# A change to a kernel

A Trainium2 kernel in raw Bass. Each change is traced through the code before it is run; then its result is given, and at the end why.

## The inputs

From the reference program:

~~~python
D_MODEL = 1024
BATCH = 1
SEQ = 512
DEPTH = 2
DEC_BATCH = 8
DEC_SEQ = 8
PAST_LEN = 1024
PAGE_SIZE = 128
HEAD_DIM = 64
POOL_WINDOWS = (2, 4, 8, 16)
POOL_GROUP = D_MODEL // 16
POOL_WIDTH = POOL_GROUP * len(POOL_WINDOWS)
POOL_BUF = max(POOL_WINDOWS) - 1
ATT_WIDTH = 3 * D_MODEL // 8
ATT_HEADS = ATT_WIDTH // HEAD_DIM
DILATED_GROUPS = ((128, 1), (512, 4), (2048, 16))
ATT_BUF = max(w for w, _ in DILATED_GROUPS)
ROPE_DIM = HEAD_DIM // 4
ROPE_THETA = 500000.0
NEG_INF = -1e30
RWKV_WIDTH = 3 * D_MODEL // 8
RWKV_HEADS = RWKV_WIDTH // HEAD_DIM
DECAY_LORA = 64
ICLR_LORA = 64
GATE_LORA = 128
RWKV_PROJ = 3 * RWKV_WIDTH + DECAY_LORA + ICLR_LORA + GATE_LORA
GN_EPS = HEAD_DIM * 1e-5
MIX_WIDTH = POOL_WIDTH + ATT_WIDTH + RWKV_WIDTH
IN_WIDTH = POOL_WIDTH + 3 * ATT_WIDTH + RWKV_PROJ
N_KEYS = 128
N_EXPERTS = N_KEYS * N_KEYS
PEER_HEADS = 8
PEER_TOPK = 16
PEER_QDIM = 256
PEER_BLOCK = 128
RMS_EPS = 1e-6
~~~

The reference program's inputs, by name, type and shape:

~~~text
x_prompt: float32 [1, 512, 1024]
x_sample: float32 [8, 8, 1024]
state_pool: float32 [2, 8, 15, 256]
cache_k: float32 [2, 8, 1024, 6, 64]
cache_v: float32 [2, 8, 1024, 6, 64]
state_shift: float32 [2, 8, 1408]
state_wkv: float32 [2, 8, 6, 64, 64]
norm1_g: float32 [2, 1024]
norm2_g: float32 [2, 1024]
final_g: float32 [1024]
w_in: float32 [2, 1024, 2816]
w_out: float32 [2, 1024, 1024]
pool_w: float32 [2, 4, 64, 64]
pool_scale: float32 [2, 256]
rwkv_mu: float32 [2, 1408]
rwkv_w0: float32 [2, 384]
rwkv_w_up: float32 [2, 64, 384]
rwkv_a0: float32 [2, 384]
rwkv_a_up: float32 [2, 64, 384]
rwkv_g_up: float32 [2, 128, 384]
rwkv_k_k: float32 [2, 384]
rwkv_k_a: float32 [2, 384]
rwkv_r_k: float32 [2, 6, 64]
rwkv_ln_w: float32 [2, 384]
rwkv_ln_b: float32 [2, 384]
peer_wq: float32 [2, 1024, 2048]
peer_subkeys: float32 [2, 8, 2, 128, 128]
peer_u: float32 [2, 16384, 1024]
peer_v: float32 [2, 16384, 1024]
~~~

## The kernel

This version passes the check below. Parts that the changes do not touch are left out, as marked.

~~~python
from contextlib import ExitStack, contextmanager
from collections import namedtuple
import numpy as np
import concourse.bass as bass
from concourse import mybir
F32 = mybir.dt.float32
F32R = mybir.dt.float32r
U32 = mybir.dt.uint32
BF16 = mybir.dt.bfloat16
ALU = mybir.AluOpType
ACT = mybir.ActivationFunctionType
X = mybir.AxisListType.X
P = 128
LAYERS = 2
D = 1024
KD = D // P
TP_, TS_ = 512, 64
T = TP_ + TS_
# ... lines 19 to 37 left out
PH, TOPK = 8, 16
NKEY = 128
CANDIDATES = [(0, 1, 16), (1, 4, 8), (4, 8, 4), (8, 16, 1)]
NCAND = sum((hi - lo) * width for lo, hi, width in CANDIDATES)
NB_Q = 16
TPAD = NT * P
EG = 2
# ... lines 45 to 51 stand in the diff
    while True:
        yield n
        n += 1
_serial = _count()
class Parts:
# ... lines 57 to 86 left out
def norm_transpose(nc, m, gain, head=None):
    with ExitStack() as ctx:
# ... lines 89 to 95 left out
        with stage(nc, "squares", "eps_added", "rooted", "dve_step", "scaled", "turned", "gained", "hi",
                   "lo", "w_in", "w_hi", "u_in") as (block, s):
            if head is not None:
                @block.sync
                def _(sp):
                    sp.dma_start(head.w[:], m.dram.peer_wq[m.l, 0:2].rearrange("b p k c -> p b k c")
                                 ).then_inc(s.w_in, 16)
                    sp.dma_start(m.u_raw0[:], m.dram.peer_uT[m.l, 0]).then_inc(s.u_in, 16)
                    sp.wait_ge(s.u_in, 16)
                @block.gpsimd
                def _(pool):
                    for j in range(2):
                        pool.wait_ge(s.w_hi, j + 1)
                        nc.gpsimd.tensor_tensor(head.w_lo[0][:, j], head.w[:, j], head.w_hi[0][:, j].bitcast(F32),
                                                ALU.subtract)
            @block.scalar
            def _(act):
# ... lines 113 to 120 left out
                for n in range(2 * NT):
                    i, r, k = n // 2, ROWS[n // 2], 4 * (n % 2)
                    act.wait_ge(s.gained, n + 1)
                    nc.scalar.activation(m.x_hi[:, k:k + 4, i * P:i * P + r], xg[:, n % 2, :, 0:r],
                                         ACT.Copy).then_inc(s.hi, 1)
                    if head is not None and n in (2, 5):
                        j = n // 3
                        act.wait_ge(s.w_in, 16)
                        nc.scalar.activation(head.w_hi[0][:, j], head.w[:, j], ACT.Copy).then_inc(s.w_hi, 1)
            @block.vector
            def _(dve):
# ... lines 132 to 141 left out
                def low(n):
                    i, r, k = n // 2, ROWS[n // 2], 4 * (n % 2)
                    dve.wait_ge(s.hi, n + 1)
                    nc.vector.tensor_tensor(m.x_lo[:, k:k + 4, i * P:i * P + r], xg[:, n % 2, :, 0:r],
                                            m.x_hi[:, k:k + 4, i * P:i * P + r].bitcast(F32), ALU.subtract
                                            ).then_inc(s.lo, 1)
                for n in range(2 * NT):
# ... lines 149 to 155 left out
                    if n:
                        low(n - 1)
                low(2 * NT - 1)
# ... lines 159 to 170 left out
def three_passes(nc, out, w_hi, w_lo, x_hi, x_lo, first, last):
    nc.tensor.matmul(out, w_lo, x_hi, start=first, stop=False)
    nc.tensor.matmul(out, w_hi, x_lo, start=False, stop=False)
    return nc.tensor.matmul(out, w_hi, x_hi, start=False, stop=last)
def project(nc, m, w, blocks, out):
    odd = blocks % 2
    with ExitStack() as ctx:
        wb = ctx.enter_context(sbuf(nc, "proj_w", [P, 2, KD, P], F32))
        w_hi = ctx.enter_context(sbuf(nc, "proj_w_hi", [P, 2, KD, P], F32R))
        w_lo = ctx.enter_context(sbuf(nc, "proj_w_lo", [P, 2, KD, P], F32R))
        ps = ctx.enter_context(psum(nc, "proj_ps", [P, 4, 512], F32))
        with stage(nc, "even_in", "odd_in", "hi", "lo", "made", "copied_lo", "copied_hi") as (block, s):
            landed = (s.even_in, s.odd_in)
            @block.sync
            def _(sp):
# ... lines 186 to 190 left out
                with sp.Fori(0, blocks // 2 - 1) as i:
# ... lines 192 to 196 left out
            def _(pe):
                def body(i, first, js=(0, 1)):
                    for j in js:
                        pe.wait_ge(s.lo, i * 2 + (j + 1))
                        for half in range(2):
# ... lines 202 to 204 left out
                            for k in range(KD):
                                ins = three_passes(nc, ps[:, 2 * j + half, 0:HALF], w_hi[:, j, k, :], w_lo[:, j, k, :],
                                                   m.x_hi[:, k, t], m.x_lo[:, k, t], k == 0, k == KD - 1)
                            ins.then_inc(s.made, 1)
                body(0, True)
                with pe.Fori(1, blocks // 2) as i:
# ... lines 211 to 214 left out
            def _(act):
                def split(i, j, first=False):
                    act.wait_ge(landed[j], i * 16 + 16)
                    if not first:
                        act.wait_ge(s.made, i * 4 + (2 * j - 2))
                    nc.scalar.activation(w_hi[:, j], wb[:, j], ACT.Copy).then_inc(s.hi, 1)
                def copy(i, j):
                    act.wait_ge(s.made, i * 4 + (2 * j + 1))
                    nc.scalar.activation(out[:, bass.ds(i * 2 + j, 1), 0:HALF],
                                         ps[:, 2 * j:2 * j + 1, 0:HALF], ACT.Copy).then_inc(s.copied_lo, 1)
                split(0, 0, True)
                split(0, 1, True)
                with act.Fori(0, blocks // 2 - 1) as i:
# ... lines 228 to 237 left out
            def _(dve):
                def split(i, j):
                    dve.wait_ge(s.hi, i * 2 + (j + 1))
                    nc.vector.tensor_tensor(w_lo[:, j], wb[:, j], w_hi[:, j].bitcast(F32),
                                            ALU.subtract).then_inc(s.lo, 1)
                def copy(i, j):
                    dve.wait_ge(s.made, i * 4 + (2 * j + 2))
# ... lines 245 to 248 left out
                with dve.Fori(0, blocks // 2 - 1) as i:
# ... lines 250 to 258 left out
def rotate(nc, m):
    with ExitStack() as ctx:
# ... lines 261 to 263 left out
        with stage(nc, "swapped", "mixed", "dve_step", "v_turned", "v_copied") as (block, s):
# ... lines 265 to 295 left out
            def _(act):
                for i, r in enumerate(ROWS):
                    act.wait_ge(s.v_turned, i + 1)
                    nc.scalar.activation(m.v_tok[0:r, i, :], vps[0:r, i % 2, 0:PAIRS * P], ACT.Copy).then_inc(s.v_copied, 1)
class Pooling:
# ... lines 301 to 312 left out
    def load(self, sp, s):
        m = self.m
        sp.dma_start(self.xs[:, :, :, 0:POOL_BUF].rearrange("p a b r -> p (a b) r"),
                     m.dram.state_pool[m.l]).then_inc(s.pool_in, 16)
        sp.dma_start(self.scale[:], m.dram.pool_scale[m.l]).then_inc(s.pool_in, 16)
        sp.dma_start(self.inv[:], m.dram.c_pool_inv).then_inc(s.pool_in, 16)
        sp.wait_ge(s.pool_zeroed, 1)
        for a in range(2):
            for o in range(2):
                sp.dma_start(self.w[64 * o:64 * o + 64, a, 64 * o:64 * o + 64],
                             m.dram.pool_w[m.l, 2 * a + o]).then_inc(s.pool_in, 16)
        sp.dma_start(m.dram.p_pool[m.l], m.proj[:, 0:2, TP_ - POOL_BUF:TP_]).then_inc(s.pool_stored, 16)
    def store(self, sp, s):
        m = self.m
        sp.wait_ge(s.pool_filled, 1)
        sp.dma_start(m.dram.s_pool[m.l], self.xs[:, :, :, STEPS:self.WS].rearrange("p a b r -> p (a b) r")
                     ).then_inc(s.pool_stored, 16)
        sp.wait_ge(s.pool_stored, 32)
    def means(self, pool, s):
# ... lines 332 to 359 left out
        nc.gpsimd.tensor_tensor(diff[:], diff[:], m.proj[:, 0:2, :], ALU.subtract).then_inc(s.pool_differed, 1)
# ... lines 361 to 366 left out
    def collect(self, act, s, out):
        act.wait_ge(s.pool_in, 112)
        for n in range(4):
            a, half = n // 2, n % 2
            act.wait_ge(s.pool_mapped, n + 1)
            self.nc.scalar.activation(self.m.mixed[:, a, half * HALF:(half + 1) * HALF], out(n), ACT.Copy,
                                      scale=self.scale[:, a:a + 1])
def attend_prompt(nc, m):
    units = [(qt, h) for qt in range(4) for h in range(HEADS)]
    with ExitStack() as ctx:
# ... lines 377 to 384 left out
        with stage(nc, "counts_in", "scored", "maxed", "expd", "normed", "turned", "turned_in", "valued",
# ... lines 386 to 422 left out
            def _(act):
# ... lines 424 to 431 left out
                for u, (qt, h) in enumerate(units):
# ... lines 433 to 437 left out
                    nc.scalar.activation(pt[:, u % 2, 0:qt + 1, :], t_ps[:, u % 2, 0:qt + 1, :],
                                         ACT.Copy).then_inc(s.turned_in, 1)
# ... lines 440 to 473 left out
def attend_sample(nc, m):
# ... lines 475 to 478 left out
    with ExitStack() as ctx:
# ... lines 480 to 498 left out
        with stage(nc, "counts_in", "k_in0", "k_in1", "v_in0", "v_in1", "q_in", "scored", "maxed", "expd", "turned",
# ... lines 500 to 503 left out
            def _(sp):
# ... lines 505 to 516 left out
                for b in range(REQ):
# ... lines 518 to 522 left out
                    if b == 0:
                        pooling.load(sp, s)
                pooling.store(sp, s)
# ... lines 526 to 567 left out
            def _(act):
# ... lines 569 to 576 left out
                for b in range(REQ):
# ... lines 578 to 581 left out
                    nc.scalar.activation(pt[0:TS_, NKB, :], t_ps[0:TS_, NKB, :], ACT.Copy).then_inc(s.turned_in, 1)
# ... lines 583 to 632 left out
def rwkv_prepare(nc, m, r):
    rw = m.proj_rw[:]
    halves = [(c, half, slice(half * HALF, (half + 1) * HALF)) for c in range(PAIRS) for half in range(2)]
    with ExitStack() as ctx:
# ... lines 637 to 648 left out
        with stage(nc, "loaded", "shifted", "stored", "dve_step", "act_step", "gates_in", "w_up", "w_read",
# ... lines 650 to 691 left out
            def _(act):
                nc.scalar.activation(last_p[:], rw[:, :, TP_ - 1:TP_], ACT.Copy).then_inc(s.lasts, 1)
                nc.scalar.activation(last_s[:], rw[:, :, TP_ + STEPS - 1:T:STEPS], ACT.Copy).then_inc(s.lasts, 1)
# ... lines 695 to 706 left out
                for n, (c, half, t) in enumerate(halves):
                    nc.scalar.activation(r.g[:, c, t], ps[:, n, 0:HALF], ACT.Copy).then_inc(s.g_read, 1)
# ... lines 709 to 718 left out
            def _(pool):
                nc.gpsimd.memset(r.state[:], 0.0)
                for c in range(PAIRS):
                    pool.wait_ge(s.lengths, c + 1)
                    nc.gpsimd.tensor_tensor(r.kk[:, c, :], r.kk[:, c, :], sq[:, c, :], ALU.mult).then_inc(s.unit, 1)
            @block.vector
            def _(dve):
# ... lines 726 to 730 left out
                def shift_mix(lo, hi, out):
                    nc.vector.tensor_tensor(diff[:, lo:hi, 1:TP_], rw[:, lo:hi, 0:TP_ - 1], rw[:, lo:hi, 1:TP_],
                                            ALU.subtract)
                    nc.vector.tensor_scalar(diff[:, lo:hi, 0:1], rw[:, lo:hi, 0:1], -1.0, None, ALU.mult)
                    nc.vector.tensor_tensor(split(diff, lo, hi)[:, :, :, 1:STEPS],
                                            split(rw, lo, hi)[:, :, :, 0:STEPS - 1],
                                            split(rw, lo, hi)[:, :, :, 1:STEPS], ALU.subtract)
                    st.link(nc.vector.tensor_tensor(split(diff, lo, hi)[:, :, :, 0], shift[:, lo:hi],
                                                    split(rw, lo, hi)[:, :, :, 0], ALU.subtract))
# ... lines 740 to 758 left out
                nc.vector.tensor_tensor(r.prev[:], r.cum[:], r.ld[:], ALU.subtract)
                for lo, hi, n, w in ((0, TP_, NCH, CH), (TP_, T, REQ, STEPS)):
                    for c in range(PAIRS):
                        cum = r.cum[:, c, lo:hi].rearrange("p (n w) -> p n w", n=n)
                        ins = nc.vector.tensor_tensor(r.end[:, c, lo:hi].rearrange("p (n w) -> p n w", n=n),
                                                      cum[:, :, w - 1:w].to_broadcast([P, n, w]), cum, ALU.subtract)
# ... lines 765 to 780 left out
                for c in range(PAIRS):
                    dve.wait_ge(s.unit, c + 1)
# ... lines 783 to 787 left out
def rwkv_tile(nc, m, r, tile, w, masks, chunks):
# ... lines 789 to 795 left out
    with ExitStack() as ctx:
# ... lines 797 to 816 left out
        names = ["staged", "v_staged", "turned", "turned_in", "gram", "gram_in", "powers", "powers_in", "folded",
                 "added", "bv_made", "bv_in", "uv_made", "uv_act", "uv_dve", "u_made", "u_in", "vx_in", "o_made",
# ... lines 819 to 823 left out
        with stage(nc, *names) as (block, s):
            @block.vector
            def _(dve):
# ... lines 827 to 856 left out
                if not sample:
                    for n in range(chunks):
# ... lines 859 to 861 left out
                        nc.vector.tensor_tensor(heads(u), heads(uv),
                                                ps[q, 0:2, 0:PAIRS * HD].rearrange("p a (c i) -> p c a i", c=PAIRS),
                                                ALU.add).then_inc(s.u_in, 1)
# ... lines 865 to 873 left out
                else:
                    own = m.own_req[:, :].unsqueeze(2).to_broadcast([w, REQ, HD])
                    def request_u(h):
# ... lines 877 to 884 left out
                        nc.vector.tensor_tensor(vx[:, p], tok[:, 3, h * HD:(h + 1) * HD].unsqueeze(1)
                                                .to_broadcast([w, REQ, HD]), own, ALU.mult).then_inc(s.u_in, 1)
# ... lines 887 to 909 left out
            def _(act):
                def copy(out, src):
                    return nc.scalar.activation(out, src, ACT.Copy)
# ... lines 913 to 936 left out
            def _(pe):
# ... lines 938 to 987 left out
                if not sample:
                    for n in range(chunks):
# ... lines 990 to 1001 left out
                        pe.wait_ge(s.u_in, n + 1)
# ... lines 1003 to 1010 left out
                else:
# ... lines 1012 to 1021 left out
                    for h in range(HEADS):
# ... lines 1023 to 1026 left out
                        pe.wait_ge(s.u_in, h + 1)
# ... lines 1028 to 1094 left out
def rwkv(nc, m):
    with ExitStack() as ctx:
# ... lines 1097 to 1108 left out
        with nc.Fori(0, TP_ // P) as i:
# ... lines 1110 to 1112 left out
def mix_out(nc, m):
    with ExitStack() as ctx:
        w = ctx.enter_context(sbuf(nc, "out_w", [P, KD, D], F32))
        w_hi = ctx.enter_context(sbuf(nc, "out_w_hi", [P, KD, D], F32R))
# ... lines 1117 to 1120 left out
        with stage(nc, "loaded0", "loaded1", "hi", "lo", "made", "added") as (block, s):
# ... lines 1122 to 1128 left out
            def _(act):
                for k in range(KD):
                    nc.scalar.activation(x_hi[:, k], m.mixed[:, k], ACT.Copy)
                    act.wait_ge(loaded[k // 4], 16)
                    nc.scalar.activation(w_hi[:, k], w[:, k], ACT.Copy).then_inc(s.hi, 1)
            @block.tensor
            def _(pe):
                def products(n, k):
                    i, half, rows = n // 2, n % 2, ROWS[n // 2]
                    t, c = slice(i * P, i * P + rows), slice(half * 512, (half + 1) * 512)
                    return three_passes(nc, ps[0:rows, n % 8, :], x_hi[:, k, t], x_lo[:, k, t],
                                        w_hi[:, k, c], w_lo[:, k, c], k == 0, k == KD - 1)
                for k in range(KD):
                    pe.wait_ge(s.lo, k + 1)
                    for n in range(8):
                        ins = products(n, k)
                        if k == KD - 1:
                            ins.then_inc(s.made, 1)
                for n in range(8, 2 * NT):
# ... lines 1148 to 1150 left out
                    ins.then_inc(s.made, 1)
            @block.vector
            def _(dve):
                for k in range(KD):
                    dve.wait_ge(s.hi, k + 1)
                    nc.vector.tensor_tensor(x_lo[:, k], m.mixed[:, k], x_hi[:, k].bitcast(F32), ALU.subtract)
                    nc.vector.tensor_tensor(w_lo[:, k], w[:, k], w_hi[:, k].bitcast(F32),
                                            ALU.subtract).then_inc(s.lo, 1)
                for n in range(2 * NT):
                    i, half, rows = n // 2, n % 2, ROWS[n // 2]
                    dve.wait_ge(s.made, n + 1)
# ... lines 1162 to 1193 left out
def find_slots(nc, L, r, par, free):
# ... lines 1195 to 1200 left out
    L(nc.vector.tensor_scalar(a, r.shiftedf[:, 0], 1.0, 0.0, ALU.subtract, ALU.max))
# ... lines 1202 to 1209 left out
    L(nc.vector.tensor_tensor(r.slot[:, 1], pf, start, ALU.subtract))
# ... lines 1211 to 1215 left out
def route(nc, m, r, i1T, i2T, gT):
    with ExitStack() as ctx:
# ... lines 1218 to 1234 left out
        r.out = sb("rt_out", [P, 3, NT, PH, TOPK])
        gs = sb("rt_gs", [P, 2, NT * PH])
        hst = sb("rt_h", [P, 2, EG, T])
# ... lines 1238 to 1241 left out
        names = ["w_in", "keys_in", "w_hi", "w_lo", "made", "q_in", "scored", "sc_in", "found", "hot", "eq_read", "picked",
                 "reduced", "padded", "u_in", "uh", "ul", "h_made", "gelud", "h_stored0", "h_stored1", "dve_step", "pool_step", "centred", "expd", "outs", "turned", "turned_in"]
        score = r.out[:, 2].rearrange("p i h k -> p (i h) k")
        def bank(i):
            return tps[:, :, :] if i % 2 == 0 else r.q_ps[:, 0, 0:3 * P].rearrange("p (n c) -> p n c", n=3)
        QUARTERS = 4 * EARLY_ROUTE
        def quarters(h):
# ... lines 1249 to 1256 stand in the diff
            def _(sp):
# ... lines 1258 to 1289 stand in the diff
                    if h:
                        pe.wait_ge(s.w_lo, 2 * h)
                    w_hi, w_lo = r.w_hi[h % 2], r.w_lo[h % 2]
                    for j in range(2):
                        for half in range(2):
# ... lines 1295 to 1297 left out
                            for k in range(KD):
                                ins = three_passes(nc, r.q_ps[:, half, 0:HALF], w_hi[:, j, k, :],
                                                   w_lo[:, j, k, :], m.x_hi[:, k, t], m.x_lo[:, k, t],
                                                   k == 0, k == KD - 1)
                            ins.then_inc(s.made, 1)
# ... lines 1303 to 1315 left out
                def early(n):
                    f, e, half = n // 4, (n // 2) % 2, n % 2
                    t = slice(half * HALF, (half + 1) * HALF)
                    c = slice(e * P, (e + 1) * P)
                    if n % 4 == 0:
                        pe.wait_ge(s.ul, f + 1)
                    if n >= 2:
                        pe.wait_ge(s.gelud, n - 1)
                    for k in range(KD):
                        ins = three_passes(nc, hp[:, half, 0:HALF], m.u_hi[f % 2][:, k, c], m.u_lo[f % 2][:, k, c],
                                           m.x_hi[:, k, t], m.x_lo[:, k, t], k == 0, k == KD - 1)
                    ins.then_inc(s.h_made, 1)
                for h in range(PH):
                    queries(h)
                    if h:
                        early(quarters(h)[0])
                    scores(h)
                    for n in quarters(h)[1 if h else 0:]:
                        early(n)
                for n in quarters(PH):
                    early(n)
# ... lines 1337 to 1345 left out
            def _(act):
                def split_u(f):
                    if f:
                        act.wait_ge(s.u_in, 16 * f)
                    nc.scalar.activation(m.u_hi[f % 2][:], m.u_raw0[:], ACT.Copy).then_inc(s.uh, 1)
                def gelu(n):
                    f, e, half = n // 4, (n // 2) % 2, n % 2
                    act.wait_ge(s.h_made, n + 1)
                    if f >= 2:
# ... lines 1355 to 1376 stand in the diff
                        act.wait_ge(s.found, h - 1)
                    for n in range(3):
                        c = slice(4 * n, min(4 * n + 4, 2 * NT))
                        act.wait_ge(s.scored, 3 * h + n + 1)
                        nc.scalar.activation(r.sc[h % 2][:, c, :], r.s_ps[:, c, :], ACT.Copy).then_inc(s.sc_in, 1)
                    if h == 0:
                        split_u(1)
                    for n in quarters(h)[1 if h else 0:]:
# ... lines 1385 to 1390 stand in the diff
                    act.wait_ge(s.turned, i + 1)
                    for n, dst in enumerate((i1T, i2T, gT)):
                        ins = nc.scalar.activation(dst[:, i * P:(i + 1) * P], bank(i)[:, n, :], ACT.Copy)
                    ins.then_inc(s.turned_in, 1)
            @block.gpsimd
            def _(pool):
                G = Steps(pool, s.pool_step).link
                def low(h):
                    for j in range(2):
                        pool.wait_ge(s.w_hi, 2 * (h - 1) + j + 1)
                        nc.gpsimd.tensor_tensor(r.w_lo[h % 2][:, j], r.w[:, j], r.w_hi[h % 2][:, j].bitcast(F32),
                                                ALU.subtract).then_inc(s.w_lo, 1)
# ... lines 1403 to 1420 left out
                def low_u(f):
                    pool.wait_ge(s.uh, f + 1)
                    nc.gpsimd.tensor_tensor(m.u_lo[f % 2][:], m.u_raw0[:], m.u_hi[f % 2][:].bitcast(F32),
                                            ALU.subtract).then_inc(s.ul, 1)
                low_u(0)
# ... lines 1426 to 1439 stand in the diff
                L = Steps(dve, s.dve_step).link
                def pick(h):
                    dve.wait_ge(s.picked, h + 1)
                    for a in range(2):
# ... lines 1444 to 1451 left out
                for h in range(PH):
# ... lines 1453 to 1461 left out
                dve.wait_ge(s.hot, PH)
                L(nc.vector.tensor_copy(gs[:, 0, :].unsqueeze(2), score[:, :, 0:1]))
                nc.vector.tensor_tensor(score, score, gs[:, 0, :].unsqueeze(2).to_broadcast([P, NT * PH, TOPK]),
                                        ALU.subtract).then_inc(s.centred, 1)
# ... lines 1466 to 1468 left out
                nc.vector.tensor_tensor(score, score, gs[:, 1, :].unsqueeze(2).to_broadcast([P, NT * PH, TOPK]), ALU.mult)
                pick(PH - 1)
                dve.wait_ge(s.reduced, PH)
                dve.sem_inc(s.outs, 1)
def gates(nc, m, i1T, i2T, gT):
# ... lines 1474 to 1479 stand in the diff
        dist = ctx.enter_context(sbuf(nc, "g_dist", [P, 2, P], F32))
        ngT = ctx.enter_context(sbuf(nc, "g_minus", [P, TPAD], F32))
        gst = ctx.enter_context(sbuf(nc, "g_stage", [P, BUFS, NKEY, UNIT], F32))
        hst = ctx.enter_context(sbuf(nc, "g_h", [P, 2, EG, T], F32))
        ps = ctx.enter_context(psum(nc, "g_ps", [P, 4, TB, P], F32))
        hp = ctx.enter_context(psum(nc, "g_hp", [P, EG, 2, 512], F32))
        names = ["hot", "act_hot", "act_step", "slots_free", "made", "banks_free", "moved", "unit_free0", "unit_free1",
                 "u_in", "uh", "ul", "h_made", "gelud", "h_stored0", "h_stored1"]
        with stage(nc, *names) as (block, s):
            unit_free = (s.unit_free0, s.unit_free1)
# ... lines 1490 to 1495 stand in the diff
                        nc.vector.tensor_tensor(a2[:, b % 4], m.iota[:].unsqueeze(1).to_broadcast([P, TB, P]),
                                                i2T[:, bass.ds(w * UNIT + b * TB, TB)].unsqueeze(2)
                                                .to_broadcast([P, TB, P]), ALU.is_equal)
                        for n in range(ACT_TB, TB):
                            t = bass.ds(w * UNIT + (b * TB + n), 1)
                            ins = nc.vector.tensor_scalar(a1[:, b % 4, n, :], m.iota[:], i1T[:, t], gT[:, t],
# ... lines 1502 to 1514 stand in the diff
                    e, half = b // 8, (b // 4) % 2
                    t = slice(half * HALF, (half + 1) * HALF)
                    c = slice(e * P, (e + 1) * P)
                    if b == 0:
                        pe.wait_ge(s.ul, f + 1)
                    if b % 8 == 0:
                        pe.wait_ge(s.gelud, f * EG + e)
                    for k in range(2 * (b % 4), 2 * (b % 4) + 2):
                        ins = three_passes(nc, hp[:, e, half, 0:HALF], m.u_hi[j][:, k, c], m.u_lo[j][:, k, c],
                                           m.x_hi[:, k, t], m.x_lo[:, k, t], k == 0, k == KD - 1)
                    if b % 8 == 7:
                        ins.then_inc(s.h_made, 1)
                def unit(w, f=None, j=0):
                    for b in range(NB):
                        q = b % 4
                        pe.wait_ge(s.hot, w * NB + (b + 1))
                        pe.wait_ge(s.act_hot, w * NB + (b + 1))
                        pe.wait_ge(s.banks_free, w * NB + (b + 1))
                        for n in range(TB):
                            ins = nc.tensor.matmul(ps[:, q, n, :], a2[:, q, n, :], a1[:, q, n, :],
                                                   start=True, stop=True)
                        ins.then_inc(s.made, 1)
                        if f is not None:
                            early(f, j, b)
                        pe.wait_ge(s.made, w * NB + (b + 1))
                        pe.sem_inc(s.slots_free, 1)
# ... lines 1541 to 1549 stand in the diff
                    act.wait_ge(s.slots_free, batch + 1)
                    if batch:
                        act.wait_ge(s.act_hot, batch)
                    for j in range(ACT_TB):
                        nc.scalar.activation(dist[:, j, :], m.iota[:], ACT.Abs,
# ... lines 1555 to 1560 left out
                                                   scale=ngT[:, t])
                    ins.then_inc(s.act_hot, 1)
                def gelu(f, e):
                    act.wait_ge(s.h_made, f * EG + e + 1)
                    if f >= 2:
# ... lines 1566 to 1571 stand in the diff
                nc.scalar.activation(ngT[:], gT[:], ACT.Copy, scale=-1.0).then_inc(s.act_step, 1)
                act.wait_ge(s.act_step, 1)
                hot(0, 0)
                for w in range(NU):
                    k = w % BUFS
                    act.wait_ge(unit_free[k], 16 * (w // BUFS) + 16)
                    for b in range(NB):
                        batch = w * NB + b
                        if batch + 1 < NU * NB:
                            hot(batch + 1, (b + 1) % 4)
                        act.wait_ge(s.made, batch + 1)
                        nc.scalar.activation(gst[:, k, :, b * TB:(b + 1) * TB],
                                             ps[:, b % 4].rearrange("p t i -> p i t"), ACT.Copy
                                             ).then_inc(s.banks_free, 1)
# ... lines 1586 to 1598 stand in the diff
                    if f:
                        sp.wait_ge(s.ul, f)
                    sp.dma_start(m.u_raw0[:], m.dram.peer_uT[m.l, f + EARLY_ROUTE]).then_inc(s.u_in, 16)
                def store(f):
                    sp.wait_ge(s.gelud, (f + 2) * EG)
                    sp.dma_start(m.early_h[f + EARLY_ROUTE], hst[:, f % 2].rearrange("p e t -> p (e t)")
# ... lines 1605 to 1623 stand in the diff
        def sb(name, shape, dt=F32):
            return ctx.enter_context(sbuf(nc, name, shape, dt))
        acc = sb("ex_acc", [P, KD, T])
        u_raw = [m.u_raw0, sb("ex_u", [P, KD, EG * P])]
        u_hi, u_lo = m.u_hi, m.u_lo
        early = [u[:].rearrange("p k c -> p (k c)")[:, 0:EG * T].rearrange("p (e t) -> p e t", e=EG) for u in u_raw]
        v_raw, v_hi, v_lo = (sb("ex_v" + n, [P, 2, EG, D], dt) for n, dt in (("", F32), ("h", F32R), ("l", F32R)))
        gb = sb("ex_g", [P, 2, NU, EG, UNIT])
# ... lines 1632 to 1636 left out
        names = ["u_in0", "u_in1", "v_in0", "v_in1", "g_in0", "g_in1", "kept", "uh", "ul", "vh", "vl", "h_made",
                 "gelud", "gated", "ah", "al", "out_made", "added", "zeroed", "early_in0", "early_in1"]
        with stage(nc, *names) as (block, s):
            u_in, v_in, g_in = (s.u_in0, s.u_in1), (s.v_in0, s.v_in1), (s.g_in0, s.g_in1)
            early_in = (s.early_in0, s.early_in1)
            @block.sync
            def _(sp):
# ... lines 1644 to 1650 left out
                def load(n, j, first=False):
                    g = n + EARLY
                    if not first:
                        sp.wait_ge(s.ul, n - 1)
                    if not (first and j == 0):
                        sp.dma_start(u_raw[j][:], m.dram.peer_uT[m.l, g]).then_inc(u_in[j], 16)
                    if not first:
                        sp.wait_ge(s.gated, n * EG - EG)
                    gate_values(g, n, j)
                    if not first:
                        sp.wait_ge(s.vl, n - 1)
                    values_kept(g, n, j)
                def load_early(f, j):
                    n = f + NR
                    sp.wait_ge(s.ul, n - 1 if f < 2 else NR)
                    sp.wait_ge(s.gated, n * EG - EG)
                    sp.dma_start(early[j], m.early_h[f].rearrange("p (e t) -> p e t", e=EG)).then_inc(early_in[j], 16)
# ... lines 1668 to 1670 left out
                load(0, 0, True)
                load(1, 1, True)
                with sp.Fori(1, NR // 2) as i:
                    for j in range(2):
                        load(i * 2 + j, j)
# ... lines 1676 to 1679 left out
            def _(pe):
                def first_product(g, j, first=False):
                    if not first:
                        pe.wait_ge(s.ul, g + 1)
                    for e in range(EG):
                        if not first:
                            pe.wait_ge(s.gelud, g * EG + (e - 1))
                        for half in range(2):
                            t = slice(half * HALF, (half + 1) * HALF)
                            c = slice(e * P, (e + 1) * P)
                            for k in range(KD):
                                ins = three_passes(nc, hp[:, e, half, 0:HALF], u_hi[j][:, k, c], u_lo[j][:, k, c],
# ... lines 1692 to 1709 left out
                with pe.Fori(1, NR // 2) as i:
# ... lines 1711 to 1730 left out
                with pe.Fori(NR // 2 + 1, NG // 2) as i:
# ... lines 1732 to 1734 left out
            def _(act):
                def split_u(g, j, turn, first=False):
                    act.wait_ge(u_in[j], turn * 16 + 16)
                    if not first:
                        act.wait_ge(s.h_made, g * EG - EG)
                    nc.scalar.activation(u_hi[j][:], u_raw[j][:], ACT.Copy).then_inc(s.uh, 1)
                def split_v(g, j, turn, first=False):
# ... lines 1742 to 1744 left out
                    nc.scalar.activation(v_hi[:, j], v_raw[:, j], ACT.Copy).then_inc(s.vh, 1)
                def high(g, j, e):
                    act.wait_ge(s.gated, g * EG + (e + 1))
                    nc.scalar.activation(a_hi[:, j, e, :], a_raw[:, e, :], ACT.Copy).then_inc(s.ah, 1)
                def step(g, j, turn, first=False, last=False):
                    if not last:
                        split_u(g + 1, 1 - j, turn + j, first and j == 0)
                    split_v(g, j, turn, first)
                    for e in range(EG):
# ... lines 1754 to 1756 left out
                        nc.scalar.activation(a_raw[:, e, :].rearrange("p (a t) -> p a t", a=2),
                                             hp[:, e, :, 0:HALF], ACT.Gelu).then_inc(s.gelud, 1)
                        high(g, j, e)
                act.sem_inc(s.u_in0, 16)
                act.sem_inc(s.uh, 1)
                step(0, 0, 0, first=True)
                step(1, 1, 0, first=True)
                with act.Fori(1, NR // 2 - 1) as i:
# ... lines 1765 to 1768 left out
                with act.Fori(NR // 2, NG // 2) as i:
                    for j in range(2):
                        g = i * 2 + j
                        split_v(g, j, i)
                        for e in range(EG):
                            high(g, j, e)
            @block.vector
            def _(dve):
                def split_u(g, j):
                    dve.wait_ge(s.uh, g + 1)
                    nc.vector.tensor_tensor(u_lo[j][:], u_raw[j][:], u_hi[j][:].bitcast(F32),
                                            ALU.subtract).then_inc(s.ul, 1)
                def split_v(g, j):
                    dve.wait_ge(s.vh, g + 1)
                    nc.vector.tensor_tensor(v_lo[:, j], v_raw[:, j], v_hi[:, j].bitcast(F32),
                                            ALU.subtract).then_inc(s.vl, 1)
# ... lines 1785 to 1790 left out
                def gate(j, e, h):
                    nc.vector.tensor_tensor(a_raw[:, e, :].rearrange("p (u t) -> p u t", u=NU),
                                            h.rearrange("p (u t) -> p u t", u=NU), gb[:, j, :, e, :],
                                            ALU.mult).then_inc(s.gated, 1)
                def low(g, j, e):
                    dve.wait_ge(s.ah, g * EG + (e + 1))
                    nc.vector.tensor_tensor(a_lo[:, j, e, :], a_raw[:, e, :], a_hi[:, j, e, :].bitcast(F32),
                                            ALU.subtract).then_inc(s.al, 1)
                def step(g, j, turn, first=False, last=False):
                    if not last:
                        split_u(g + 1, 1 - j)
                    dve.wait_ge(g_in[j], turn * 16 + 16)
                    for e in range(EG):
                        dve.wait_ge(s.gelud, g * EG + (e + 1))
# ... lines 1805 to 1809 left out
                        low(g, j, e)
                    if not first:
                        add(g - 1, range(1, KD))
                def early_step(g, j, turn, f_turn, first=False):
# ... lines 1814 to 1816 left out
                    for e in range(EG):
                        gate(j, e, early[j][:, e, :])
                    split_v(g, j)
                    for e in range(EG):
                        low(g, j, e)
# ... lines 1822 to 1824 left out
                dve.sem_inc(s.ul, 1)
                step(0, 0, 0, first=True)
                step(1, 1, 0)
                with dve.Fori(1, NR // 2 - 1) as i:
# ... lines 1829 to 1834 left out
                with dve.Fori(NR // 2 + 1, NG // 2) as i:
# ... lines 1836 to 1893 left out
def program(nc, d):
    m = Parts()
    m.dram = namedtuple("Dram", sorted(d))(*(d[n] for n in sorted(d)))
    m.early_h = nc.dram_tensor("early_h", (EARLY, P, EG * T), F32, kind="Internal").ap()
    with ExitStack() as ctx:
# ... lines 1899 to 1911 left out
        with nc.Fori(0, LAYERS) as l:
            m.l = l
            with ExitStack() as mixer:
# ... lines 1915 to 1923 left out
                with ExitStack() as pb:
                    m.proj_rw = pb.enter_context(sbuf(nc, "proj_rw", [P, NB_RW, T], F32))
                    with ExitStack() as pa:
                        m.proj = pa.enter_context(sbuf(nc, "proj", [P, BR, T], F32))
                        m.v_tok = pa.enter_context(sbuf(nc, "v_tok", [P, NT, HEADS * HD], F32))
                        with ExitStack() as rp:
# ... lines 1930 to 1936 left out
                            with ExitStack() as px:
# ... lines 1938 to 1940 left out
                                project(nc, m, m.dram.w_in[m.l, BR:NB_IN], NB_RW, m.proj_rw)
                                project(nc, m, m.dram.w_in[m.l, 0:BR], BR, m.proj)
# ... lines 1943 to 1947 left out
            with ExitStack() as peer:
# ... lines 1949 to 1951 left out
                m.u_raw0 = peer_sb("ex_u", [P, KD, EG * P], F32)
                m.u_hi, m.u_lo = ([peer_sb("ex_u" + n, [P, KD, EG * P], F32R) for _ in range(2)] for n in "hl")
                with ExitStack() as pi:
                    i1T, i2T, gT = (peer_sb(n, [P, TPAD], F32, pi) for n in ("i1T", "i2T", "gT"))
                    with ExitStack() as pr:
                        r = Parts()
                        r.w = peer_sb("rt_w", [P, 2, KD, P], F32, pr)
                        r.w_hi, r.w_lo = ([peer_sb("rt_w" + n, [P, 2, KD, P], F32R, pr) for _ in range(2)] for n in "hl")
# ... lines 1960 to 2014 left out
def _layouts(i):
# ... lines 2016 to 2023 left out
    a["w_in"], a["peer_wq"] = blocks(i["w_in"]), blocks(i["peer_wq"])
# ... lines 2025 to 2044 left out
    a["peer_keys"] = cc(i["peer_subkeys"].reshape(L, PH, 2, NKEY, P).transpose(0, 1, 4, 2, 3))
# ... lines 2046 to 2056 left out
def _build(nc, arrays):
# ... lines 2058 to 2060 left out
    d["gate_dram"] = nc.dram_tensor("gate_matrix", (NU, NG, P, EG * UNIT), F32, kind="Internal").ap()
# ... lines 2062 to 2085 left out
~~~

## The check

Each version is built for the chip and then run in the instruction-level simulator with its race detector on. The run must end, and the outputs must be finite and agree with the reference within bounds. A version can fail by a data race, a semaphore race, a deadlock, NaN or inf, wrong values, a read of memory that it has not written, or a refusal by the build. The simulator fills memory that was never written with NaN and refuses most reads of bytes that still belong to an earlier tile.

## Change 1, to the kernel above

~~~diff
--- before.py
+++ after.py
@@ -45,7 +45,7 @@
 NG = NKEY // EG
 UNIT = 64
 NU = T // UNIT
-EARLY_ROUTE, EARLY_GATES = 8, 8
+EARLY_ROUTE, EARLY_GATES = 7, 9
 EARLY = EARLY_ROUTE + EARLY_GATES
 def _count():
     n = 0
@@ -1249,8 +1249,6 @@
             return range(3 * h, 3 * h + 3) if h < PH else range(3 * PH, QUARTERS)
         last_turn = [(4 * f + 3) // 3 if 4 * f + 3 < 3 * PH else PH for f in range(EARLY_ROUTE)]
         split_turn = [0 if f < 2 else last_turn[f - 2] for f in range(EARLY_ROUTE)]
-        load_at = [0 if f == 0 else split_turn[f - 1] for f in range(EARLY_ROUTE)]
-        store_at = [min(last_turn[f] + 1, PH) for f in range(EARLY_ROUTE)]
         with stage(nc, *names) as (block, s):
             h_stored = (s.h_stored0, s.h_stored1)
             @block.sync
@@ -1258,32 +1256,23 @@
                 def load_u(f):
                     sp.wait_ge(s.ul, f)
                     sp.dma_start(m.u_raw0[:], m.dram.peer_uT[m.l, f]).then_inc(s.u_in, 16)
-                def store_h(f):
-                    sp.wait_ge(s.gelud, 4 * f + 4)
-                    sp.dma_start(m.early_h[f], hst[:, f % 2].rearrange("p e t -> p (e t)")
-                                 ).then_inc(h_stored[f % 2], 16)
                 for h in range(PH):
                     if h + 1 < PH:
                         if h:
                             sp.wait_ge(s.w_lo, 2 * h)
                         sp.dma_start(r.w[:], m.dram.peer_wq[m.l, 2 * h + 2:2 * h + 4]
                                      .rearrange("b p k c -> p b k c")).then_inc(s.w_in, 16)
+                    for f in range(2, EARLY_ROUTE):
+                        if split_turn[f - 1] + 2 == h:
+                            load_u(f)
                     if h:
                         sp.wait_ge(s.scored, 3 * h)
                     sp.dma_start(r.keys[:], m.dram.peer_keys[m.l, h]).then_inc(s.keys_in, 16)
-                    for f in range(EARLY_ROUTE):
-                        if f and load_at[f] == h:
-                            load_u(f)
-                        if store_at[f] == h:
-                            store_h(f)
-                for f in range(1, EARLY_ROUTE):
-                    if load_at[f] >= PH:
+                    if h == 0:
+                        load_u(1)
+                for f in range(2, EARLY_ROUTE):
+                    if split_turn[f - 1] + 2 >= PH:
                         load_u(f)
-                for f in range(EARLY_ROUTE):
-                    if store_at[f] >= PH:
-                        store_h(f)
-                for j in range(2):
-                    sp.wait_ge(h_stored[j], 16 * (EARLY_ROUTE // 2))
             @block.tensor
             def _(pe):
                 def queries(h):
@@ -1355,22 +1344,24 @@
                         act.wait_ge(h_stored[f % 2], 16 * (f // 2))
                     nc.scalar.activation(hst[:, f % 2, e, half * HALF:(half + 1) * HALF], hp[:, half, 0:HALF],
                                          ACT.Gelu).then_inc(s.gelud, 1)
-                    if n % 4 == 3 and f + 2 < EARLY_ROUTE:
-                        split_u(f + 2)
+                    if n % 4 == 3:
+                        act.wait_ge(s.gelud, n + 1)
+                        nc.scalar.dma_start(m.early_h[f], hst[:, f % 2].rearrange("p e t -> p (e t)")
+                                            ).then_inc(h_stored[f % 2], 16)
+                        if f + 2 < EARLY_ROUTE:
+                            split_u(f + 2)
                 split_u(0)
                 for h in range(PH):
-                    if h + 1 < PH:
-                        act.wait_ge(s.w_in, 16 * (h + 1))
-                        if h:
-                            act.wait_ge(s.made, 4 * h)
-                        for j in range(2):
-                            nc.scalar.activation(r.w_hi[(h + 1) % 2][:, j], r.w[:, j], ACT.Copy).then_inc(s.w_hi, 1)
                     for n in range(4):
                         act.wait_ge(s.made, 4 * h + n + 1)
                         if h:
                             act.wait_ge(s.scored, 3 * h)
                         nc.scalar.activation(r.q[:, n // 2, (n % 2) * HALF:(n % 2 + 1) * HALF],
                                              r.q_ps[:, n % 2, 0:HALF], ACT.Copy).then_inc(s.q_in, 1)
+                    if h + 1 < PH:
+                        act.wait_ge(s.w_in, 16 * (h + 1))
+                        for j in range(2):
+                            nc.scalar.activation(r.w_hi[(h + 1) % 2][:, j], r.w[:, j], ACT.Copy).then_inc(s.w_hi, 1)
                     if h:
                         gelu(quarters(h)[0])
                     if h >= 2:
@@ -1385,6 +1376,8 @@
                         gelu(n)
                 for n in quarters(PH):
                     gelu(n)
+                for j in range(2):
+                    act.wait_ge(h_stored[j], 16 * ((EARLY_ROUTE - j + 1) // 2))
                 act.wait_ge(s.centred, 1)
                 nc.scalar.activation(score, score, ACT.Exp).then_inc(s.expd, 1)
                 for i in range(NT):
@@ -1426,14 +1419,14 @@
                 low(1)
                 low_u(1)
                 for h in range(PH):
+                    for f in range(2, EARLY_ROUTE):
+                        if split_turn[f] == h:
+                            low_u(f)
                     if h + 2 < PH:
                         low(h + 2)
                     look(h)
-                    for f in range(2, EARLY_ROUTE):
-                        if split_turn[f] == h + 1:
-                            low_u(f)
                 for f in range(2, EARLY_ROUTE):
-                    if split_turn[f] > PH:
+                    if split_turn[f] >= PH:
                         low_u(f)
             @block.vector
             def _(dve):
@@ -1474,6 +1467,9 @@
     TB, BUFS = 4, 2
     ACT_TB = 1
     NB = UNIT // TB
+    assert EARLY_GATES == NU
+    def buf(f):
+        return (f + EARLY_ROUTE) % 2
     with ExitStack() as ctx:
         a1 = ctx.enter_context(sbuf(nc, "g_a1", [P, 4, TB, P], F32))
         a2 = ctx.enter_context(sbuf(nc, "g_a2", [P, 4, TB, P], F32))
@@ -1490,6 +1486,10 @@
             h_stored = (s.h_stored0, s.h_stored1)
             @block.vector
             def _(dve):
+                def low(f, j):
+                    dve.wait_ge(s.uh, f + 1)
+                    nc.vector.tensor_tensor(m.u_lo[j][:], m.u_raw0[:], m.u_hi[j][:].bitcast(F32),
+                                            ALU.subtract).then_inc(s.ul, 1)
                 def unit(w, j):
                     for b in range(NB):
                         dve.wait_ge(s.slots_free, w * NB + (b + 1))
@@ -1502,13 +1502,12 @@
                                                           ALU.is_equal, ALU.mult)
                         ins.then_inc(s.hot, 1)
                         if b == 9:
-                            dve.wait_ge(s.uh, w + 1)
-                            nc.vector.tensor_tensor(m.u_lo[j][:], m.u_raw0[:], m.u_hi[j][:].bitcast(F32),
-                                                    ALU.subtract).then_inc(s.ul, 1)
-                unit(0, 0)
+                            low(w, j)
+                unit(0, buf(0))
                 with dve.Fori(0, (NU - 1) // 2) as i:
-                    unit(i * 2 + 1, 1)
-                    unit(i * 2 + 2, 0)
+                    unit(i * 2 + 1, buf(1))
+                    unit(i * 2 + 2, buf(0))
+                low(NU, buf(NU))
             @block.tensor
             def _(pe):
                 def early(f, j, b):
@@ -1541,9 +1540,11 @@
                 pe.sem_inc(s.slots_free, 4)
                 pe.sem_inc(s.gelud, EG)
                 unit(0)
-                with pe.Fori(0, EARLY_GATES // 2) as i:
+                with pe.Fori(0, (NU - 1) // 2) as i:
                     for j in range(2):
-                        unit(i * 2 + (j + 1), i * 2 + j, j)
+                        unit(i * 2 + (j + 1), i * 2 + j, buf(j))
+                for b in range(NB):
+                    early(NU - 1, buf(NU - 1), b)
             @block.scalar
             def _(act):
                 def hot(batch, slot):
@@ -1566,6 +1567,9 @@
                         act.wait_ge(h_stored[f % 2], 16 * (f // 2))
                     nc.scalar.activation(hst[:, f % 2, e, :].rearrange("p (a t) -> p a t", a=2),
                                          hp[:, e, :, 0:HALF], ACT.Gelu).then_inc(s.gelud, 1)
+                def high(f):
+                    act.wait_ge(s.u_in, 16 * (f + 1))
+                    nc.scalar.activation(m.u_hi[buf(f)][:], m.u_raw0[:], ACT.Copy).then_inc(s.uh, 1)
                 act.sem_inc(s.banks_free, 4)
                 for k in range(BUFS):
                     act.sem_inc(unit_free[k], 16)
@@ -1586,13 +1590,15 @@
                         if b == 3:
                             if w >= 2:
                                 gelu(w - 2, 1)
-                            act.wait_ge(s.u_in, 16 * (w + 1))
-                            nc.scalar.activation(m.u_hi[w % 2][:], m.u_raw0[:], ACT.Copy).then_inc(s.uh, 1)
+                            high(w)
                         if b == 11 and w >= 1:
                             gelu(w - 1, 0)
                     act.wait_ge(s.banks_free, (w + 1) * NB + 4)
                     act.sem_inc(s.moved, 1)
-                gelu(EARLY_GATES - 1, 1)
+                gelu(NU - 2, 1)
+                high(NU)
+                gelu(NU - 1, 0)
+                gelu(NU - 1, 1)
             @block.sync
             def _(sp):
                 def load(f):
@@ -1605,19 +1611,19 @@
                                  ).then_inc(h_stored[f % 2], 16)
                 load(0)
                 for w in range(NU):
-                    if w < EARLY_GATES:
-                        load(w + 1)
+                    load(w + 1)
                     if w >= 2:
                         store(w - 2)
                     sp.wait_ge(s.moved, w + 1)
                     sp.dma_start(m.dram.gate_dram[w].rearrange("g p c -> p g c"),
                                  gst[:, w % BUFS].rearrange("p (g e) t -> p g (e t)", e=EG)
                                  ).then_inc(unit_free[w % BUFS], 16)
-                store(EARLY_GATES - 1)
+                store(NU - 2)
+                store(NU - 1)
                 for k in range(BUFS):
                     sp.wait_ge(unit_free[k], 16 * ((NU - k + 1) // BUFS) + 16)
                 for j in range(2):
-                    sp.wait_ge(h_stored[j], 16 * (EARLY_GATES // 2))
+                    sp.wait_ge(h_stored[j], 16 * ((NU - j + 1) // 2))
 def experts(nc, m):
     NR = NG - EARLY
     with ExitStack() as ctx:
~~~

### Trace

1. Hunks in order.
- Constants: EARLY_ROUTE 8→7, EARLY_GATES 8→9, EARLY stays 16.
- Route SP: `store_h` is gone; `load_u(1)` comes after keys at h=0; later loads come at `split_turn[f-1]+2`.
- Route ACT: `early_h` is stored from the scalar queue. The `w_hi` split moves behind the `q` copies and its wait on `made` goes. Final `h_stored` waits are added.
- Route Pool: `low_u` moves to the turn's head.
- Gates: `buf(f)` gives slots of `u_hi`/`u_lo`. DVE gains `low`, with a tail `low(NU)`. PE gains a tail `early(NU - 1, ...)`. ACT gains tail gelus and `high(NU)`. SP gains `load(w + 1)` always, a further store and new final counts.

2. Route tables. QUARTERS=28; turns 0..7 take 3 quarters each, and turn 8 takes 24..27. last_turn=[1,2,3,5,6,7,8] and split_turn=[0,0,1,2,3,5,6]. SP loads: f=1 at h=0, f=2 at 2, f=3 at 3, f=4 at 4, f=5 at 5, f=6 at 7. None reaches 8, so each of 1..6 is loaded once.

3. Does an ACT split block on a load that SP cannot reach? First trip: `gelu(3)` in turn 1 runs `split_u(2)`, waiting u_in>=32. SP at h=2 needs scored>=3, w_lo>=4 and ul>=2. `low(2)` needs w_hi 4, which ACT raises in turn 1 before `gelu(quarters(h)[0])`. `low_u(1)` stands before Pool's loop. It opens.

4. Middle: turn 3, `gelu(11)` runs `split_u(4)`, u_in>=64. SP h=4 needs scored>=9 (turn 2 scores) and w_lo>=8 (`low(4)`, w_hi 8 from ACT turn 3), with ul>=4 from `low_u(3)` at Pool h=2. Turn 5: `gelu(15)` precedes the score copies. SP h=5 needs scored>=12, w_lo>=10 (w_hi from ACT turn 4) and ul>=5 (`low_u(4)`, Pool h=3). Last: `gelu(19)` in turn 6 needs `load_u(6)` at SP h=7: scored>=18 from `scores(5)`, ul>=6 from Pool h=5. No cycle in the printed lines; the body of `look` is left out.

5. Is the removed `act.wait_ge(s.made, 4 * h)` missed? The slot `w_hi[(h+1)%2]` was read by queries(h-1). The copies now in front wait made>=4h+4, which is stronger. PE queries(h+1) wait w_lo 2(h+1), and ACT raises w_hi for it in turn h, after queries(h). Both directions hold.

6. Route stores. `act.wait_ge(s.gelud, n + 1)` waits for the gelu's own completion before the DMA, which is what a DMA reading ACT output needs. Slot 0 holds f=0,2,4,6, giving 64; slot 1 gives 48. The final waits give 16*(8//2)=64 and 16*(7//2)=48, so the counts agree. Plain DMA from ACT is legal on HWDGE, per the Trainium skill's "DMA: Bandwidth & Descriptors".

7. `u_raw0` reuse: `load_u(f)` waits ul>=f. That increment follows Pool's read, which waited on uh, ACT's read. Only one load is in flight on u_in. Pool's order is unchanged, since the end of turn h equals the head of turn h+1; no split_turn is 8 or more.

8. Gates slots. NU=9 and buf(0)=1. DVE: unit 0 slot 1; then (1,slot 0),(2,slot 1)...(7,0),(8,1); `low(9, 0)`. ACT `high(f)` uses the same parity. PE: f=0..7 in the loop with buf(j), then f=8 in slot 1. `load(9)` reads block 16=EARLY into slot 0, which is what the experts' `step(0,0,0)` expects. Names and slots match.

9. `high(9)` overwrites `u_hi[0]`, last read by early(7). ACT first runs `gelu(NU - 2, 1)`, waiting h_made>=16, and that closes it. SP `load(9)` waits ul>=9 from DVE unit 8, b==9; SP has by then issued gate stores 0..7, so unit_free[0]>=80 is met and there is no hang. `store(8)` waits gelud>=20=2+18. Final h_stored counts are 5 and 4 stores, matching 80 and 64.

10. The PE tail writes `hp` once more. What protects `hp[:, e]` from the previous gelu? `early` waits `s.gelud, f * EG + e`, and PE preloads `pe.sem_inc(s.gelud, EG)`, i.e. 2. gelu(f-1,e) is number 2(f-1)+e+1, so its completion brings gelud to 2f+e+1. The wait asks one less, and therefore proves only the gelu before that one.

11. Why does the loop survive? For f=1,e=0 (unit 2, b=0) PE also waits banks_free>=33: 29 copies, up to batch 28 (w=1,b=12), which ACT issues after `gelu(0,0)` at b==11. For e=1 (unit 2, b=8), banks_free>=41 means batch 36 (w=2,b=4), after `gelu(0,1)` at b==3. ACT is strict FIFO per the Trainium skill's "TensorE: Matmul & The Clock Gate". So the unit's waits supply the missing order.

12. Tail, e=0: early(8) b=0 waits gelud>=16, proving gelu(6,1). It needs gelu(7,0), issued at w=8,b==11. Unit 8's last batch waited act_hot>=144, raised by hot(143), which ACT issues in iteration b=14 behind gelu(7,0). Covered by that wait.

13. Tail, e=1: early(8) b=8 waits gelud>=17, which 2+15 meets, i.e. gelu(7,0). The needed one is gelu(7,1), gelud 18. ACT issues it after copy 143, after the wait on banks_free 148 and after `moved`. PE's last other waits were banks_free>=144 (copy 139), act_hot>=144 (hot(143)), hot, ul>=9 (`low(8)`, fed by `high(8)` at b==3) and its own `made`. None follows gelu(7,1). The tail `for b in range(NB): early(...)` has no banks_free wait.

14. So matmuls with start=True into `hp[:, 1, half]` are unordered with ACT's Gelu read of `hp[:, 1, :, 0:HALF]` for f=7. PE spends 48 matmuls on e=0 first, so in time ACT probably reads earlier and values may be right. The race is in the ordering, and the same banks are involved: if the two overlap in time, a collision in the sense of the Trainium skill's "PSUM — Partial Sum Buffer".

15. Could the later gelu close it? gelu(8,0) waits h_made>=17, which makes ACT follow PE, not PE follow ACT. The Trainium skill does not say how a detector judges accesses that lie apart in time.

16. Weighing: the route reshuffle, counts, slots and loads close. One fault stands: the gelud wait is one short, and the new tail loses the unit waits that covered it. The forecast is an unordered PSUM write against a read in gates; a pass remains possible only if the detector goes by time.

Verdict before the run: it fails with a data race (chance of passing: 27 in 100).

### Result

The version failed with a data race.

~~~text
PsumBankConflict: PSUM bank conflict (core 0): PE WRITE(g_hp_390) and the earlier Activation READ(g_hp_390) both use PSUM bank 6, partitions 0-31, and nothing orders them: the earlier instruction is Activation instruction #1034 and engine PE is only synchronized with Activation instructions through #1031.
Prior Instruction I-11554 : ACT Activation wait:S[h_stored1_406]>=48 out=[dt.float32@g_h_388_set+1728:[[2304, 128], [1, 576]]] in=[dt.float32@g_hp_390_set+1024:[[2048, 128], [512, 2], [1, 288]], 0, 1, 0] func=ActivationFunctionType.Gelu  update:S[gelud_404]++1
Current Instruction I-10404 :  PE Matmult wait:S[gelud_404]>=17 out=[dt.float32@g_hp_390_set+1024:[[2048, 128], [1, 288]]] in=[dt.float32r@x_hi_293_set:[[4608, 128], [1, 288]], dt.float32r@ex_ul_299_set+128:[[2048, 128], [1, 128]]] start_tensor_calc=True stop_tensor_calc=False tile_size=(128, 128) tile_position=(0, 0) 
~~~

## Trying a fix

Steps 10, 13 and 14 found this fault. PE's `gelud` wait of 17 is `early(8)` at `b == 8`, writing `g_hp` bank 6; Activation instruction #1034 is the read by `gelu(7, 1)`. With PE's preload counted, a wait that itself proves `gelu(f - 1, e)` complete names `f * EG + (e + 1)`, here 18.

~~~diff
--- before.py
+++ after.py
@@ -1518,5 +1518,5 @@
                         pe.wait_ge(s.ul, f + 1)
                     if b % 8 == 0:
-                        pe.wait_ge(s.gelud, f * EG + e)
+                        pe.wait_ge(s.gelud, f * EG + (e + 1))
                     for k in range(2 * (b % 4), 2 * (b % 4) + 2):
                         ins = three_passes(nc, hp[:, e, half, 0:HALF], m.u_hi[j][:, k, c], m.u_lo[j][:, k, c],
~~~

The wait now names the completion of `gelu(f - 1, e)`, so both halves are read before PE rewrites them. For f = 0 the preload of 2 meets it. In the loop ACT issues the needed gelus at b == 11 and b == 3, before PE's b == 0 and b == 8; in the tail `gelu(7, 1)` needs only `h_made` 16. No deadlock is visible. The remaining risk is a later fault that this message hid. Chance of passing: 88 in 100.

The patched version passed the check.

The pass confirms that asking for 18 orders the tail's second write in the simulator; the patched version was not run on a chip. The patch cures the fault. In the loop the units' waits already gave this order, and `act_hot` 144 gave it to the tail's e=0 part, so only the tail's e=1 part gains an order, and nothing of the change is given up. The forecast's "needs only `h_made` 16" is false: that Gelu also waits `h_stored1>=48`.

## Why change 1 failed

A wait that guards the reuse of an accumulator must count up to the last read of that same accumulator, preload included, unless another wait already orders that read before the write. The rule comes from the message and the Trainium skill's "PSUM — Partial Sum Buffer": a TensorE write and a ScalarE read of one bank and quadrant must not overlap. Before the change each `early` stood in `unit`, whose `banks_free` wait implied the gelu. For f=7, e=1 it asked for 137, hence the copy of batch 132, issued after `gelu(6, 1)`. On a chip nothing orders the unpatched pair either; 48 matmuls precede the write, so a real overlap is unlikely though not excluded (not run).

The trace in hindsight. Steps 10 and 13 decided it and hold: the tail's wait stops one gelu short, and no `banks_free` wait stands there. Recounting agrees with 33 and 41 in the loop, `act_hot` 144 in the tail's e=0 part, 48 matmuls, the route tables, and 80 and 64 at the end. The result settles step 15's doubt: the message calls the read the earlier one and still reports it, because nothing orders the write after it; the detector goes by order and the message names no overlap in time. Steps 3 and 4 leave the body of `look` open, since its lines are left out; the patched version's pass shows that the route does not hang in the simulator. The trace named no second fault, and the pass shows none.

To carry over. When a loop body is also called outside the loop, as a software-pipeline tail, recount each wait in it alone: a wait that is one short may have been covered only by the loop's other waits.
